# A change to a kernel

A Trainium2 kernel in raw Bass. Each change is traced through the code before it is run; then its result is given, and at the end why.

## The inputs

From the reference program:

~~~python
D_MODEL = 1024
BATCH = 1
SEQ = 512
DEPTH = 2
N_MIXERS = 2
ALPHA = (2 * DEPTH) ** 0.25
BETA = (8 * DEPTH) ** -0.25
LN_EPS = 1e-5
N_A = (DEPTH + 1) // 2
N_B = DEPTH // 2
D_FF = 2816
ML_HEADS = 4
ML_DQK = D_MODEL // (2 * ML_HEADS)
ML_DV = D_MODEL // ML_HEADS
ML_QK = ML_HEADS * ML_DQK
ML_PROJ = 2 * ML_QK + 2 * D_MODEL + 4 * ML_HEADS
CHUNK = 64
HEAD_DIM = 64
N_Q_HEADS = D_MODEL // HEAD_DIM
N_KV_HEADS = 4
GROUP = N_Q_HEADS // N_KV_HEADS
WINDOW = 128
BLOCK = 128
AT_PROJ = (N_Q_HEADS + 2 * N_KV_HEADS) * HEAD_DIM
MASK_VALUE = -1e30
HG_HEADS = 4
HG_DIM = 128
HG_WIDTH = HG_HEADS * HG_DIM
HG_CHUNK = 64
NSA_HEADS = 8
NSA_KV_HEADS = 2
NSA_GROUP = NSA_HEADS // NSA_KV_HEADS
NSA_DIM = 64
NSA_WIDTH = NSA_HEADS * NSA_DIM
NSA_KV_WIDTH = NSA_KV_HEADS * NSA_DIM
CMP_LEN = 32
CMP_STRIDE = 16
CMP_HIDDEN = 256
SLC_LEN = 64
SLC_TOP = 16
SLC_QBLOCK = 32
WINDOW_2 = 512
SWA_QBLOCK = 128
N_BRANCH = 3
MIX_WIDTH = HG_WIDTH + NSA_WIDTH
ROPE_THETA = 10000.0
def setup_inputs(seed=0):
    out = dict(first_inputs(seed))
    for name, value in second_inputs(seed + 1).items():
        if name != "x":
            out[name + "_2"] = value
    return out
def setup_inputs(seed=0):
    import zlib
    import numpy as np
    out = dict(_drawn_inputs(seed))
    spreads = {}
    factors = {'ml_norm_g': 8.0,
     'at_sink': 8.0,
     'hg_lb_logits_2': 8.0,
     'q_gain_2': 7.082,
     'k_gain_2': 7.718,
     'cmp_pe_k_2': 7.852}
    for name, (base, spread) in spreads.items():
        noise = np.random.default_rng([zlib.crc32(name.encode()), seed]).standard_normal(out[name].shape)
        drawn = base * np.exp(spread * noise) if base else spread * noise
        out[name] = __import__('jax').numpy.asarray(drawn.astype(out[name].dtype))
    for name, factor in factors.items():
        out[name] = (out[name] * factor).astype(out[name].dtype)
    return out
~~~

## The kernel

This version passes the check below. Parts that the changes do not touch are left out, as marked.

~~~python
from contextlib import ExitStack
import numpy as np
import concourse.bass as bass
from concourse import mybir
P = 128
T = 512
D = 1024
KD = D // P
FF = 2816
KF = FF // P
ALPHA = 4 ** 0.25
LN_EPS = 1e-5
RMS_EPS = 1e-6
NEG = -1e30
UT = 8
NRAW = 5
NW = 4
NLD = 4
AHEAD = 2
ALU = mybir.AluOpType
ACT = mybir.ActivationFunctionType
AX = mybir.AxisListType.X
F32 = mybir.dt.float32
F32R = mybir.dt.float32r
U32 = mybir.dt.uint32
V_LNG, V_LNB = 0, 48
V_EPS = 96
V_GB = 100
V_MNG = 104
V_SINK = 112
V_LB = 128
V_HGN = 144
V_QG, V_KG = 146, 148
V_NM, V_NF = 156, 172
V_N = 192
def lay_tables():
    p = np.arange(P)[:, None]
    f = np.arange(P)[None, :]
    one = np.ones((P, P), np.float32)
    causal = np.where(f >= p, 0.0, NEG)
    acausal = np.where(f <= p, 0.0, NEG)
    t = {"ident": (p == f), "mean1024": one / 1024}
    for h in (16, 8, 4, 2, 1):
        t[f"lv{h}"] = (p // (2 * h) == f // (2 * h)) & (p % (2 * h) < h) & (f % (2 * h) >= h)
    t["mean128"] = one / 128
    t["keep"] = np.broadcast_to((np.arange(T) % P != 0)[None, :], (P, T))
    t["le"] = acausal
    rot = np.zeros((P, P))
    for i in range(P):
        if i % 64 < 32:
            rot[i + 32, i] = -1.0
        else:
            rot[i - 32, i] = 1.0
    t["rot"] = rot
    t["mean64"] = (p // 64 == f // 64) / 64.0
    ends = np.arange(31) * 16 + 31
    tok = np.arange(4)[None, :, None] * P + p[:, :, None]
    seen = np.zeros((P, 4, 32), bool)
    seen[:, :, :31] = ends[None, None, :] <= tok
    t["cneg"] = np.where(seen, 0.0, NEG).reshape(P, P)
    t["cone"] = seen.reshape(P, P).astype(np.float32)
    half = 32
    freqs = np.float32(10000.0) ** (-np.arange(half, dtype=np.float32) / np.float32(half))
    ang = np.arange(T, dtype=np.float32)[None, :] * freqs[np.arange(P) % half][:, None]
    t["cos"] = np.cos(ang.astype(np.float32))
    t["sin"] = np.sin(ang.astype(np.float32))
    t["mle"] = acausal
    t["mge"] = causal
    t["one"] = one
    t["mean256"] = one / 256
    kj = np.arange(3 * P)[None, :]
    rel = p - kj + P
    t["dist"] = np.where(np.abs(rel) <= P, np.abs(rel), 1e30)
    return {k: np.ascontiguousarray(v, np.float32) for k, v in t.items()}
def table_spans():
    at, spans = 0, {}
    for k, v in lay_tables().items():
        spans[k] = (at, v.shape[1])
        at += v.shape[1]
    return spans, at
SPANS, TABLE_N = table_spans()
MARKS = []
class Queue:
    def __init__(self, sem):
        self.sem = sem
        self.n = 0
        self.items = []
        self.seen = {}
    def wait(self, waits):
        for w in waits:
            if w is None:
                continue
            if isinstance(w, (list, tuple)) and not (len(w) == 2 and isinstance(w[0], str)):
                self.wait(w)
                continue
            sem, value = w
            if self.seen.get(sem, 0) < value:
                self.seen[sem] = value
                self.items.append(("wait", sem, value))
    def put(self, fn, waits, signal=True):
        self.wait(waits)
        if not signal:
            self.items.append(("do", fn, None))
            return None
        self.n += 1
        self.items.append(("do", fn, self.sem))
        return (self.sem, self.n)
    def play(self, eng, sems):
        for kind, a, b in self.items:
            if kind == "wait":
                eng.wait_ge(sems[a], b)
            else:
                ins = a(eng)
                if b is not None:
                    ins.then_inc(sems[b], 1)
class Vec(Queue):
    def tt(self, out, a, b, op, *w):
        return self.put(lambda e: e.tensor_tensor(out, a, b, op), w)
    def ts(self, out, a, s1, op0, *w, s2=None, op1=None):
        if op1 is None:
            return self.put(lambda e: e.tensor_scalar(out, a, s1, None, op0), w)
        return self.put(lambda e: e.tensor_scalar(out, a, s1, s2, op0, op1), w)
    def stt(self, out, a, s, b, op0, op1, *w):
        return self.put(lambda e: e.scalar_tensor_tensor(out=out, in0=a, scalar=s, in1=b, op0=op0, op1=op1), w)
    def copy(self, out, a, *w):
        return self.put(lambda e: e.tensor_copy(out, a), w)
    def recip(self, out, a, *w):
        return self.put(lambda e: e.reciprocal(out, a), w)
    def scan(self, out, a, b, op0, op1, *w):
        return self.put(lambda e: e.tensor_tensor_scan(out, a, b, 0.0, op0, op1), w)
    def maxneg(self, out, a, *w):
        return self.put(lambda e: e.tensor_reduce(out, a, AX, ALU.max, negate=True), w)
    def pick(self, out, mask, a, *w):
        return self.put(lambda e: e.copy_predicated(out, mask, a), w)
    def fill(self, out, v, *w):
        return self.put(lambda e: e.memset(out, v), w)
class Act(Queue):
    def act(self, out, a, func, *w, scale=1.0, bias=0.0, total=None):
        if total is None:
            return self.put(lambda e: e.activation(out, a, func, bias=bias, scale=scale), w)
        return self.put(lambda e: e.activation(out, a, func, bias=bias, scale=scale, accum_out=total), w)
    def copy(self, out, a, *w):
        return self.put(lambda e: e.activation(out, a, ACT.Copy), w)
class Pe(Queue):
    def mm(self, out, l, r, start, stop, *w, signal=False):
        return self.put(lambda e: e.matmul(out, l, r, start=start, stop=stop), w, signal)
    def turn(self, out, a, ident, *w, signal=False):
        return self.put(lambda e: e.transpose(out, a, ident), w, signal)
class Buf:
    def __init__(self, ap):
        self.ap = ap
        self.free = []
def f32(ap):
    return ap.bitcast(F32)
def interleave(main, side, ratio):
    owed = 0.0
    for _ in main:
        owed += ratio
        while owed >= 1.0:
            owed -= 1.0
            if next(side, "end") == "end":
                owed = -1e9
    for _ in side:
        pass
def run_all(g):
    for _ in g:
        pass
def build(nc, xin, wst, vec, tab, mats_in, out, plan):
    with ExitStack() as ctx:
        def sem(name):
            return ctx.enter_context(nc.semaphore(name))
        def sb(name, shape, dt=F32, scope=ctx):
            return scope.enter_context(nc.sbuf_tensor(name, shape, dt))
        sems = {k: sem("s_" + k) for k in ("pe", "dve", "act", "pool", "out")}
        for i in range(NLD):
            sems[f"ld{i}"] = sem(f"s_ld{i}")
        for i in range(NRAW):
            sems[f"raw{i}"] = sem(f"s_raw{i}")
        pe, dve, act, pool = Pe("pe"), Vec("dve"), Act("act"), Vec("pool")
        sp = Queue("sp")
        ps = ctx.enter_context(nc.psum_tensor("ps", [P, 8, 512], F32))
        bank = [Buf(ps[:, i, :]) for i in range(8)]
        raw = [sb(f"raw{i}", [P, UT * P]) for i in range(NRAW)]
        whi = [sb(f"whi{i}", [P, UT * P], F32R) for i in range(NW)]
        wlo = [sb(f"wlo{i}", [P, UT * P], F32R) for i in range(NW)]
        xr = sb("xr", [P, KD, T])
        xh = sb("xh", [P, KD, T], F32R)
        xl = sb("xl", [P, KD, T], F32R)
        vc = sb("vc", [P, V_N])
        res = sb("res", [P, 2 * P])
        tmp = [Buf(sb(f"tmp{i}", [P, T])[:, :]) for i in range(5)]
        ident, mean1024 = res[:, 0:P], res[:, P:2 * P]
        def table(tile, first, last=None):
            a = SPANS[first][0]
            z = sum(SPANS[last or first])
            return load(tile, tab[:, a:z])
        loads = [0]
        def load(dst, src, *w):
            i, n = loads[0] % NLD, loads[0] // NLD
            loads[0] += 1
            sp.wait([w, (f"ld{i}", 16 * n) if n else None])
            sp.items.append(("dma", lambda e: e.dma_start(dst, src), f"ld{i}"))
            return (f"ld{i}", 16 * (n + 1))
        n_units = wst.shape[0]
        unit = [0]
        prepared = [0]
        ready = {}
        spent = {}
        rawfree = {}
        def prep(u):
            if u >= n_units:
                return
            r, s = u % NRAW, u % NW
            sp.wait([rawfree.get(u - NRAW)])
            sp.items.append(("dma", lambda e: e.dma_start(raw[r][:, :], wst[u, :, :]), f"raw{r}"))
            landed = (f"raw{r}", 16 * (u // NRAW + 1))
            prepared[0] = u + 1
            return landed
        landed = {}
        fetched = [0]
        def fetch(u):
            while fetched[0] <= u and fetched[0] < n_units:
                landed[fetched[0]] = prep(fetched[0])
                fetched[0] += 1
        split_n = [0]
        def split(u):
            while split_n[0] <= u and split_n[0] < n_units:
                v = split_n[0]
                fetch(v + NRAW - 1)
                r, s = v % NRAW, v % NW
                a = act.copy(whi[s][:, :], raw[r][:, :], landed[v], spent.get(v - NW))
                d = dve.tt(wlo[s][:, :], raw[r][:, :], f32(whi[s][:, :]), ALU.subtract, landed[v], a, spent.get(v - NW))
                ready[v] = [a, d]
                rawfree[v] = d
                split_n[0] += 1
        tile_n = [0]
        def gemm(kt, hi, lo, out, waits, *w, first=True, last=True, n=None):
            tok = None
            for k in range(kt):
                u, j = divmod(tile_n[0], UT)
                need = []
                if j == 0 or k == 0:
                    split(u + AHEAD)
                    need = ready[u]
                s = u % NW
                wh, wl = whi[s][:, j * P:(j + 1) * P], wlo[s][:, j * P:(j + 1) * P]
                a = first and k == 0
                b = last and k == kt - 1
                pe.mm(out, wh, hi(k), a, False, need, waits(k), *(w if k == 0 else ()))
                pe.mm(out, wh, lo(k), False, False)
                tok = pe.mm(out, wl, hi(k), False, b, signal=(j == UT - 1 or k == kt - 1))
                if j == UT - 1:
                    spent[u] = tok
                tile_n[0] += 1
                if k % UT in st["ticks"]:
                    tick()
            return tok
        def pair(b0, b1):
            u = tile_n[0] // UT
            split(u + 1 + AHEAD)
            toks = [None, None]
            for k in range(KD):
                for i, b in enumerate((b0, b1)):
                    s = (u + i) % NW
                    wh, wl = whi[s][:, k * P:(k + 1) * P], wlo[s][:, k * P:(k + 1) * P]
                    pe.mm(b.ap, wh, xh[:, k, :], k == 0, False, ready[u + i], st["x"][k], b.free)
                    pe.mm(b.ap, wh, xl[:, k, :], False, False)
                    toks[i] = pe.mm(b.ap, wl, xh[:, k, :], False, k == KD - 1, signal=(k == KD - 1))
                if k in st["ticks"]:
                    tick()
            spent[u], spent[u + 1] = toks
            tile_n[0] += 2 * UT
            st["xused"] = toks[1]
            tick()
            return toks
        pending = []
        def spawn(g, now=False):
            if now:
                next(g, None)
            pending.append(g)
        def tick():
            for g in list(pending):
                if next(g, "end") == "end":
                    pending.remove(g)
        def drain():
            while pending:
                tick()
        def take(free):
            while not free:
                yield
            return free.pop(0)
        st = {"xr": [None] * KD, "x": [[] for _ in range(KD)], "xused": None, "ticks": (3,)}
        rot = [0]
        def next_bank(k=4):
            b = bank[rot[0] % k]
            rot[0] += 1
            return b
        def xk(k):
            return st["x"][k]
        def project(b):
            t = gemm(KD, lambda k: xh[:, k, :], lambda k: xl[:, k, :], b.ap, xk, b.free)
            st["xused"] = t
            tick()
            return t
        xs = xin.rearrange("(k p) t -> p k t", p=P)
        fetch(0)
        xt = [load(xr[:, 0:4, :], xs[:, 0:4, :]), load(xr[:, 4:8, :], xs[:, 4:8, :])]
        fetch(1)
        c0 = [load(vc[:, :], vec), table(res[:, :], "ident", "mean1024")]
        for k in range(KD):
            a = act.copy(xh[:, k, :], xr[:, k, :], xt[k // 4])
            d = dve.tt(xl[:, k, :], xr[:, k, :], f32(xh[:, k, :]), ALU.subtract, a)
            st["x"][k] = [a, d]
            st["xr"][k] = d
            if k == 1:
                split(1)
        dve.wait([c0])
        act.wait([c0])
        pe.wait([c0])
        def prescale():
            for k in range(KD):
                st["xr"][k] = pool.ts(xr[:, k, :], xr[:, k, :], ALPHA, ALU.mult, st["xr"][k], s2=1.0, op1=ALU.mult)
        class Norm:
            def __init__(self, square):
                self.square = square
                self.acc = tmp[4]
                self.tok = None
            def add(self, k, t):
                z = xr[:, k, :]
                if self.square:
                    if k == 0:
                        self.tok = act.act(self.acc.ap, z, ACT.Square, t, self.acc.free)
                    else:
                        s = tmp[k % 2]
                        a = act.act(s.ap, z, ACT.Square, t, s.free)
                        self.tok = pool.tt(self.acc.ap, self.acc.ap, s.ap, ALU.add, a, self.tok)
                        s.free = [self.tok]
                elif k == 0:
                    self.tok = pool.put(lambda e: e.tensor_copy(self.acc.ap, z), [t, self.acc.free])
                else:
                    self.tok = pool.tt(self.acc.ap, self.acc.ap, z, ALU.add, t, self.tok)
        def layer_norm(nm, l, scale_next):
            b = next_bank()
            m = pe.mm(b.ap, mean1024, nm.acc.ap, True, True, nm.tok, b.free, signal=True)
            nm.acc.free = [m]
            b2 = next_bank()
            t = None
            dt = []
            for k in range(KD):
                d = dve.tt(xr[:, k, :], xr[:, k, :], b.ap, ALU.subtract, m, st["xr"][k])
                dt.append(d)
                s = tmp[k % 2]
                a = act.act(s.ap, xr[:, k, :], ACT.Square, d, s.free)
                t = pe.mm(b2.ap, mean1024, s.ap, k == 0, k == KD - 1, a, b2.free if k == 0 else None, signal=True)
                s.free = [t]
            b.free = [dt[-1]]
            sd, rc = tmp[2], tmp[3]
            a = act.act(sd.ap, b2.ap, ACT.Sqrt, t, sd.free, bias=vc[:, V_EPS:V_EPS + 1])
            b2.free = [a]
            r = dve.recip(rc.ap, sd.ap, a, rc.free)
            sd.free = [r]
            for k in range(KD):
                g, o = vc[:, V_LNG + 8 * l + k:V_LNG + 8 * l + k + 1], vc[:, V_LNB + 8 * l + k:V_LNB + 8 * l + k + 1]
                n = dve.tt(xr[:, k, :], xr[:, k, :], rc.ap, ALU.mult, r)
                a = act.act(xh[:, k, :], xr[:, k, :], ACT.Identity, n, st["xused"], scale=g, bias=o)
                y = dve.ts(xr[:, k, :], xr[:, k, :], g, ALU.mult, a, n, s2=o, op1=ALU.add)
                d = dve.tt(xl[:, k, :], xr[:, k, :], f32(xh[:, k, :]), ALU.subtract, y, st["xused"])
                st["x"][k] = [a, d]
                st["xr"][k] = d
            rc.free = [d]
            if scale_next:
                prescale()
        def rms_norm(nm, col):
            b = next_bank()
            m = pe.mm(b.ap, mean1024, nm.acc.ap, True, True, nm.tok, b.free, signal=True)
            nm.acc.free = [m]
            sd, rc = tmp[2], tmp[3]
            a = act.act(sd.ap, b.ap, ACT.Sqrt, m, sd.free, bias=vc[:, V_EPS + 1:V_EPS + 2])
            b.free = [a]
            r = dve.recip(rc.ap, sd.ap, a, rc.free)
            sd.free = [r]
            for k in range(KD):
                g = vc[:, col + k:col + k + 1]
                s = tmp[k % 2]
                n = dve.tt(s.ap, xr[:, k, :], rc.ap, ALU.mult, r, st["xr"][k], s.free)
                a = act.act(xh[:, k, :], s.ap, ACT.Copy, n, st["xused"], scale=g)
                d = dve.stt(xl[:, k, :], s.ap, g, f32(xh[:, k, :]), ALU.mult, ALU.subtract, a, n, st["xused"])
                s.free = [d]
                st["x"][k] = [a, d]
            rc.free = [d]
        def residual(k, b, t, by, nm):
            d = dve.stt(xr[:, k, :], b.ap, by, xr[:, k, :], ALU.mult, ALU.add, t, st["xr"][k])
            b.free = [d]
            st["xr"][k] = d
            if nm is not None:
                nm.add(k, d)
        mem_free = []
        def ffn(by, nm):
            scope = ExitStack()
            hh = sb(f"hh{unit[0]}", [P, KF, T], F32R, scope)
            hl = sb(f"hl{unit[0]}", [P, KF, T], F32R, scope)
            unit[0] += 1
            free = list(mem_free)
            hready = []
            for j in range(KF):
                bg, bu = next_bank(), next_bank()
                tg, tu = pair(bg, bu)
                s, h = tmp[j % 2], tmp[2 + j % 2]
                a = act.act(s.ap, bg.ap, ACT.Silu, tg, s.free)
                d = dve.tt(h.ap, s.ap, bu.ap, ALU.mult, a, tu, h.free)
                bg.free, bu.free, s.free = [a], [d], [d]
                a = act.copy(hh[:, j, :], h.ap, d, free)
                d = dve.tt(hl[:, j, :], h.ap, f32(hh[:, j, :]), ALU.subtract, a, free)
                h.free = [d]
                hready.append([a, d])
            for f in range(KD):
                b = next_bank()
                t = gemm(KF, lambda k: hh[:, k, :], lambda k: hl[:, k, :], b.ap, lambda k: hready[k], b.free)
                residual(f, b, t, by, nm)
            mem_free[:] = [t]
            scope.close()
        def out_proj(nm):
            bs = [next_bank(), next_bank()]
            for f, t in enumerate(pair(*bs)):
                residual(f, bs[f], t, 1.0, nm)
            for f in range(2, KD):
                b = next_bank()
                t = project(b)
                residual(f, b, t, 1.0, nm)
        def to_tokens(dst, src, b, *w):
            for i in range(4):
                t = pe.turn(b.ap[:, i * P:(i + 1) * P], src[:, i * P:(i + 1) * P], ident, *(list(w) + b.free if i == 0 else []), signal=(i == 3))
            c = dve.copy(dst, b.ap.rearrange("p (i f) -> p i f", i=4), t)
            b.free = [c]
            return t, c
        def mark(name):
            MARKS.append((name, sum(x[0] == "do" for x in pe.items)))
        def fence(last=None):
            if last is None:
                last = [(q.sem, q.n) for q in (pe, act, dve, pool) if q.n]
            for q in (pe, act, dve, pool, sp):
                q.wait(list(last))
        def col(c, n=1, rows=slice(0, P)):
            return vc[rows, c:c + n]
        def over(ap, n):
            return ap[:, None, :].broadcast_to([ap.shape[0], n, ap.shape[1]])
        def along(ap, n):
            return ap[:, :, None].broadcast_to([ap.shape[0], ap.shape[1], n])
        def zeros(places):
            for x in places:
                t = pool.fill(x, 0.0, (pool.sem, pool.n))
            return t
        def store_parts(k, src, *w):
            a = act.copy(xh[:, k, :], src, *w)
            d = dve.tt(xl[:, k, :], src, f32(xh[:, k, :]), ALU.subtract, a, *w)
            st["x"][k] = [a, d]
            return d
        def mlstm():
            fence(mem_free)
            scope = ExitStack()
            def bufs(name, n, shape):
                return [Buf(sb(f"m{name}{i}", shape, F32, scope)) for i in range(n)]
            qb, kb, vb = bufs("q", 2, [P, T]), bufs("k", 2, [P, T]), bufs("v", 2, [P, 4, 2 * P])
            og = sb("mo", [P, 8, T], F32, scope)
            hs = sb("mh", [P, 8, T], F32, scope)
            tb = sb("mtb", [P, 4 * P], F32, scope)
            le, ge, one, mean256 = (tb[:, i * P:(i + 1) * P] for i in range(4))
            ct = table(tb[:, :], "mle", "mean256")
            rows = [sb(f"mr{i}", [64, T], F32, scope) for i in range(3)]
            nM, nm, fx = (r[:, :] for r in rows)
            at = sb("mat", [P, 4 * 64], F32, scope)
            nb, nkb, eb = bufs("n", 2, [P, T]), bufs("nk", 2, [P, T]), bufs("e", 2, [P, T])
            wt, pt = bufs("w", 2, [P, T]), bufs("p", 2, [P, T])
            banks, temps = bank[2:8], tmp[0:5]
            done = {}
            st["ticks"] = (2, 5)
            def gates(b, t):
                four = []
                for _ in range(4):
                    four.append((yield from take(temps)))
                g, f, e1, e2 = (x.ap for x in four)
                a = act.act(g, b.ap, ACT.Identity, t, [x.free for x in four], bias=col(V_GB))
                b.free = [a]
                d = dve.copy(f[0:64, :], g[64:128, :], a)
                yield
                a = act.act(e1[0:64, :], f[0:64, :], ACT.Abs, d)
                a = act.act(e2[0:64, :], e1[0:64, :], ACT.Exp, a, scale=-1.0)
                d = dve.ts(e2[0:64, :], e2[0:64, :], 1.0, ALU.add, a)
                a = act.act(e1[0:64, :], e2[0:64, :], ACT.Ln, d)
                d = dve.stt(f[0:64, :], f[0:64, :], 0.0, e1[0:64, :], ALU.min, ALU.subtract, a)
                d1 = dve.fill(e2[0:64, :], 1.0)
                yield
                dve.scan(e1[0:32, :], e2[0:32, :], f[0:32, :], ALU.mult, ALU.add, d, d1)
                d = dve.scan(e1[32:64, ::-1], e2[32:64, :], f[32:64, ::-1], ALU.mult, ALU.add)
                d = dve.tt(fx, g[0:64, :], e1[0:64, :], ALU.subtract, d)
                dve.scan(f[0:32, :], fx[0:32, :], fx[0:32, :], ALU.max, ALU.max, d)
                d = dve.scan(f[32:64, ::-1], fx[32:64, ::-1], fx[32:64, ::-1], ALU.max, ALU.max)
                d = dve.ts(nM, f[0:64, :], -1.0, ALU.mult, d, s2=1.0, op1=ALU.mult)
                r = dve.tt(nm, nM, e1[0:64, :], ALU.subtract, d)
                for x in four:
                    x.free = [r]
# ... lines 502 to 505 left out
                for i in range(4):
                    t = pe.turn(b.ap[:, i * 64:(i + 1) * 64], fx[:, i * P:(i + 1) * P], ident[0:64, 0:64], r, b.free, signal=True)
                done["at"] = act.copy(at[:, :], b.ap[:, 0:256], t)
                b.free = [done["at"]]
                banks.append(b)
                done["rows"] = r
                spawn(bound(0, 0))
            def bound(h, r):
                n = 2 * h + r
                one_row = ident[0:64, 32 * r + h:32 * r + h + 1].broadcast_to([64, P])
                m, nk, e = nb[n % 2], nkb[n % 2], eb[n % 2]
                b = yield from take(banks)
# ... lines 518 to 523 left out
                banks.append(b)
                blocks = lambda x: x.rearrange("p (i f) -> p i f", i=4)
                d = dve.tt(blocks(nk.ap[:, :]), blocks(m.ap[:, :]), over(ge if r == 0 else le, 4), ALU.add, a, nk.free, ct)
                done["b", n] = (a, a2, d)
            def mix(h):
                need = [("q", h), ("k", h), ("v", h, 0), ("v", h, 1), "at"]
                while any(x not in done for x in need):
                    yield
                q, k, v = qb[h % 2], kb[h % 2], vb[h % 2]
                for r in range(2):
                    n = 2 * h + r
                    while ("b", n) not in done:
                        yield
                    if n < 7:
                        spawn(bound((n + 1) // 2, (n + 1) % 2))
                    a, a2, d = done["b", n]
                    m, e, nk = nb[n % 2], eb[n % 2], nkb[n % 2]
                    acc = None
                    for i, s in enumerate(range(4) if r == 0 else range(3, -1, -1)):
                        lo, hi = (s * P, T) if r == 0 else (0, (s + 1) * P)
                        b = yield from take(banks)
                        w, p = wt[i % 2], pt[i % 2]
                        t = pe.mm(b.ap[:, lo:hi], k.ap[:, s * P:(s + 1) * P], q.ap[:, lo:hi], True, True, b.free, done["q", h], done["k", h], signal=True)
                        bias = at[:, s * 64 + 32 * r + h:s * 64 + 32 * r + h + 1]
                        x = act.act(w.ap[:, s * P:(s + 1) * P], nk.ap[:, s * P:(s + 1) * P], ACT.Exp, d, done["at"], w.free, bias=bias)
                        olo, ohi = ((s + 1) * P, T) if r == 0 else (0, s * P)
                        if ohi > olo:
                            x = act.act(w.ap[:, olo:ohi], m.ap[:, olo:ohi], ACT.Exp, bias=bias)
                        y = dve.tt(p.ap[:, lo:hi], b.ap[:, lo:hi], w.ap[:, lo:hi], ALU.mult, x, t, p.free)
                        w.free = b.free = [y]
                        banks.append(b)
                        yield
                        if acc is None:
                            acc = []
                            for _ in range(3):
                                acc.append((yield from take(banks)))
                        for c in range(3):
                            l = one if c == 2 else v.ap[:, s, c * P:(c + 1) * P]
                            t = pe.mm(acc[c].ap[:, lo:hi], l, p.ap[:, lo:hi], i == 0, i == 3, y, ct, done["v", h, c % 2],
                                      acc[c].free if i == 0 else None, signal=(c == 2))
                        p.free = [t]
                    nk.free = m.free = [x]
                    if r == 1:
                        q.free = k.free = v.free = [t]
                    spawn(finish(h, r, acc, e, a2, t))
                    yield
            def finish(h, r, acc, e, a2, t):
                s1 = yield from take(temps)
                x = act.act(s1.ap, acc[2].ap, ACT.Abs, t, s1.free)
                acc[2].free = [x]
                banks.append(acc[2])
                y = dve.tt(s1.ap, s1.ap, e.ap[:, :], ALU.max, x, a2)
                e.free = [y]
                y = dve.recip(s1.ap, s1.ap, y)
                for c in range(2):
                    o = hs[:, 2 * h + c, :]
                    if r == 0:
                        y2 = dve.tt(o, acc[c].ap, s1.ap, ALU.mult, y)
                        done["h", 2 * h + c] = y2
                        acc[c].free = [y2]
                    else:
                        s = yield from take(temps)
                        y2 = dve.tt(s.ap, acc[c].ap, s1.ap, ALU.mult, y, s.free)
                        acc[c].free = [y2]
                        g = pool.tt(o, o, s.ap, ALU.add, y2, done["h", 2 * h + c])
                        s.free = [g]
                        temps.append(s)
# ... lines 591 to 594 left out
                yield
                banks.extend(acc[0:2])
                if r == 0:
                    return
                yield
                b = yield from take(banks)
                w = [done["h", 2 * h], done["h", 2 * h + 1]]
                pe.mm(b.ap, mean256, hs[:, 2 * h, :], True, False, w, b.free)
                t = pe.mm(b.ap, mean256, hs[:, 2 * h + 1, :], False, True, signal=True)
                ss = []
                for c in range(2):
                    d = dve.tt(hs[:, 2 * h + c, :], hs[:, 2 * h + c, :], b.ap, ALU.subtract, t)
                    s = yield from take(temps)
                    ss.append(s)
                    a = act.act(s.ap, hs[:, 2 * h + c, :], ACT.Square, d, s.free)
                b.free = [d]
                yield
                for c in range(2):
                    t = pe.mm(b.ap, mean256, ss[c].ap, c == 0, c == 1, a, b.free, signal=True)
                s, s2 = ss
                s2.free = [t]
                temps.append(s2)
# ... lines 617 to 624 left out
                temps.append(s)
            def copied(b, t, dst, scale, key):
                done[key] = act.act(dst.ap[:, :], b.ap, ACT.Copy, t, dst.free, scale=scale)
                b.free = [done[key]]
# ... lines 629 to 666 left out
        def window():
# ... lines 668 to 704 left out
            def first(n):
                t, i = units[n]
                j0, j1 = max(0, i - 1), min(3, i + 1)
                for g in range(2):
                    b = bank[2 * (n % 2) + g]
                    x = pe.mm(b.ap[:, 0:(j1 - j0 + 1) * P], q[:, t, i * P:(i + 1) * P],
                              kz[:, g, t // 4, j0 * P:(j1 + 1) * P], True, True, b.free, signal=True)
                stage[n] = x
            def second(n):
# ... lines 714 to 730 left out
                stage[n] = act.act(es, es, ACT.Exp, d2)
            def scale(n):
                t, i = units[n]
                w = (min(3, i + 1) - max(0, i - 1) + 1) * P
# ... lines 735 to 785 left out
        class Hgrn:
            def __init__(self, l, hres, scope, banks, temps):
                self.l, self.hres, self.banks, self.temps = l, hres, banks, temps
                def bufs(name, n, shape):
                    return [Buf(sb(f"h{name}{l}{i}", shape, F32, scope)) for i in range(n)]
                self.q, self.k, self.b = bufs("q", 2, [P, T]), bufs("k", 2, [P, T]), bufs("b", 2, [P, T])
                self.v = bufs("v", 2, [P, 4, P])
                self.x, self.qe, self.ke = bufs("x", 3, [P, T]), bufs("qe", 2, [P, T]), bufs("ke", 2, [P, T])
                self.ad, self.ao = bufs("ad", 2, [P, T]), bufs("ao", 1, [P, 6 * P])
                tb = sb(f"htb{l}", [P, 6 * P + T], F32, scope)
                self.lbs = lbs = sb(f"hlb{l}", [P, 48], F32, scope)
                self.ct = table(tb[:, :], "lv16", "keep")
                self.keep = tb[:, 6 * P:]
                self.mask = {h: tb[:, i * P:(i + 1) * P].bitcast(U32) for i, h in enumerate((16, 8, 4, 2, 1))}
                self.mask[0] = ident.bitcast(U32)
                self.mean128 = tb[:, 5 * P:6 * P]
                l0, l1 = col(V_LB, 4), col(V_LB + 4, 4)
                self.c = c = [lbs[:, 4 * i:4 * i + 4] for i in range(8)]
                d = dve.tt(c[0], l0, l1, ALU.max)
                d = dve.tt(c[1], l0, c[0], ALU.subtract, d)
                d = dve.tt(c[2], l1, c[0], ALU.subtract, d)
                a = act.act(lbs[:, 4:12], lbs[:, 4:12], ACT.Exp, d)
                d = dve.tt(c[3], c[1], c[2], ALU.add, a)
                d = dve.recip(c[3], c[3], d)
                d = dve.tt(c[4], c[1], c[3], ALU.mult, d)
                d = dve.tt(c[5], c[2], c[3], ALU.mult, d)
                d = dve.tt(c[5], c[4], c[5], ALU.add, d)
                d = dve.tt(c[6], c[4 + l], c[4], ALU.subtract, d)
                self.lb_ok = dve.ts(c[7], c[6], -1.0, ALU.mult, d, s2=1.0, op1=ALU.add)
                self.chain = [dve.fill(x.ap[:, :], 0.0) for x in self.ad]
                self.off = [None] * 4
                self.count = [0] * 4
                self.done = {}
            def project(self, h):
                q, k, bb, v = self.q[h % 2], self.k[h % 2], self.b[h % 2], self.v[h % 2]
                bs = [next_bank(2), next_bank(2)]
                ts = pair(*bs) if h == 0 else (project(bs[0]), project(bs[1]))
                b, t = bs[0], ts[0]
                a = act.act(q.ap[:, :], b.ap, ACT.Silu, t, q.free)
                self.done["q", h] = a
                b.free = [a]
                b, t = bs[1], ts[1]
                a = act.act(bb.ap[:, :], b.ap, ACT.Sigmoid, t, bb.free)
                b.free = [a]
                d = dve.ts(bb.ap[:, :], bb.ap[:, :], self.c[7][:, h:h + 1], ALU.mult, a, self.lb_ok, s2=self.c[6][:, h:h + 1], op1=ALU.add)
                self.done["k", h] = dve.ts(k.ap[:, :], bb.ap[:, :], -1.0, ALU.mult, d, k.free, s2=1.0, op1=ALU.add)
                b = next_bank(2)
                t = project(b)
                a = act.act(bb.ap[:, :], bb.ap[:, :], ACT.Ln, self.done["k", h])
                self.done["b", h] = dve.scan(bb.ap[:, :], self.keep, bb.ap[:, :], ALU.mult, ALU.add, a, self.ct)
                spawn(transposed(v, v.ap[:, :, :], b, t, self.banks, self.temps, self.done, ("v", h)), now=True)
                b = next_bank(2)
                t = project(b)
                self.done["g", h] = act.act(self.hres[:, h, :], b.ap, ACT.Silu, t)
                b.free = [self.done["g", h]]
                spawn(self.mix(h))
# ... lines 842 to 902 left out
            def between(self, h, x, x2):
# ... lines 904 to 923 left out
                K = lambda i: ek.ap[:, i * P:(i + 1) * P]
                Q = lambda i: qq.ap[:, i * P:(i + 1) * P]
# ... lines 926 to 987 left out
            def __init__(self, l, scope, early, banks, temps):
                self.l, self.banks, self.temps = l, banks, temps
                self.q = sb(f"nq{l}", [P, 4, T], F32, scope)
                self.kz = sb(f"nk{l}", [P, 2, 2, T], F32, scope)
                self.vt = sb(f"nv{l}", [P, 2, 4, P], F32, scope)
                tb = sb(f"ntb{l}", [P, 5 * P + 2 * T], F32, scope)
                self.mats = sb(f"nm{l}", [P, 2, 160], F32, scope)
                self.kc = sb(f"nkc{l}", [P, 2, 32], F32, scope)
                self.zero = zeros([x for g in range(2) for x in (self.kz[64 - 64 * g:128 - 64 * g, g, :, :], self.kc[64 - 64 * g:128 - 64 * g, g, :])])
                self.vcm = sb(f"nvc{l}", [32, P], F32, scope)
                self.gt = sb(f"ng{l}", [P, 4, 24], F32, scope)
                self.st1 = sb(f"ns{l}", [P, 80], F32, scope)
                self.le, self.rotm, self.mean64, self.cneg, self.cone = (tb[:, i * P:(i + 1) * P] for i in range(5))
                self.ct = [table(tb[:, :], "le", "sin"), load(self.mats[:, :, :], mats_in[l].rearrange("c p n -> p c n"))]
                self.cos, self.sin = tb[:, 5 * P:5 * P + T], tb[:, 5 * P + T:]
                self.xx = sb(f"nx{l}", [P, 16, 62], F32, early)
                self.xxh = sb(f"nxh{l}", [P, 16, 62], F32R, early)
                self.xxl = sb(f"nxl{l}", [P, 16, 62], F32R, early)
                self.hid = sb(f"nh{l}", [P, 2, 62], F32, early)
                self.cc = sb(f"nc{l}", [P, 2, T], F32, early)
                self.qg = dve.ts(self.st1[:, 0:1], col(V_QG + l), 0.125, ALU.mult, s2=1.0, op1=ALU.mult)
                self.done = {}
# ... lines 1010 to 1057 left out
            def plain(self, c):
                b = next_bank(2)
                t = project(b)
                self.done["c", c] = act.copy(self.cc[:, c, :], b.ap, t)
                b.free = [self.done["c", c]]
            def key(self, c):
                b = next_bank(2)
                t = project(b)
                spawn(self.freed(b, [self.kz[64 * g:64 * g + 64, g, c, :] for g in range(2)], col(V_KG + 4 * self.l + 1 + c), t, ("k", c)), now=True)
            def query(self, c):
                b = next_bank(2)
                t = project(b)
                spawn(self.freed(b, self.q[:, c, :], self.st1[:, 0:1], t, ("q", c)), now=True)
            def freed(self, b, dst, gain, t, key):
                s = yield from take(self.temps)
                a = act.copy(s.ap, b.ap, t, s.free)
                b.free = [a]
                yield from self.head_norm(dst, s.ap, gain, self.cos, self.sin, T, a, s, self.temps, key)
            def value(self, c):
                b = next_bank(2)
                t = project(b)
                spawn(transposed(Buf(None), self.vt[:, c, :, :], b, t, self.banks, self.temps, self.done, ("v", c)), now=True)
            def gates(self):
                b = next_bank(2)
                t = project(b)
                spawn(self.gate_task(b, t), now=True)
# ... lines 1084 to 1135 left out
        def attend(o, scope):
# ... lines 1137 to 1180 left out
            def first(n):
                t, g, i = units[n]
                for br in range(2):
                    b = bank[2 * (n % 2) + br]
                    stage[n] = pe.mm(b.ap[:, 0:(i + 1) * P], q[:, t, i * P:(i + 1) * P],
                                     kz[:, g, br, 0:(i + 1) * P], True, True, b.free, signal=True)
            def second(n):
# ... lines 1188 to 1200 left out
                stage[n] = a
            def scale(n):
                t, g, i = units[n]
                head = t + 4 * g
# ... lines 1205 to 1336 left out
        for k in range(KD):
            sp.wait([st["xr"][k]])
            sp.items.append(("dma", lambda e, k=k: e.dma_start(outs[:, k, :], xr[:, k, :]), "out"))
        sp.items.append(("wait", "out", 16 * KD))
        block = ctx.enter_context(nc.Block())
        @block.sync
        def _(e):
            for kind, a, b in sp.items:
                if kind == "wait":
                    e.wait_ge(sems[a], b)
                else:
                    a(e).then_inc(sems[b], 16)
        @block.tensor
        def _(e):
            pe.play(e, sems)
        @block.vector
        def _(e):
            dve.play(e, sems)
        @block.scalar
        def _(e):
            act.play(e, sems)
        @block.gpsimd
        def _(e):
            pool.play(e, sems)
PLAN = [("scale",), ("ffn_ln", 0, True), ("mlstm", 1), ("ffn_ln", 2, True), ("ffn_ln", 3, True), ("window", 4),
# ... lines 1362 to 1372 left out
def head_pairs(order, dim=64):
    return np.concatenate([np.arange(h * dim, (h + 1) * dim) for h in order])
WIN_ORDER = [h for t in range(8) for h in ((t % 4) + 8 * (t // 4), (t % 4) + 4 + 8 * (t // 4))]
NSA_ORDER = [h for t in range(4) for h in (t, 4 + t)]
def stream(inp, plan):
    parts = []
    def ffn(w_in, w_out):
        w = columns(w_in).reshape(2, KF, KD, P, P)
        parts.append(w.transpose(1, 0, 2, 3, 4).reshape(-1, P, P))
        parts.append(columns(w_out))
# ... lines 1383 to 1386 left out
        elif step[0] in ("ffn_rms", "ffn_end"):
# ... lines 1388 to 1420 left out
def vectors(inp):
    v = np.zeros((P, V_N), np.float32)
    def put(at, a):
        a = np.asarray(a).reshape(-1, P)
        v[:, at:at + a.shape[0]] = a.T
# ... lines 1426 to 1433 left out
    for l in range(2):
        put(V_LB + 4 * l, inp["hg_lb_logits_2"][l])
        v[:, V_HGN + l] = inp["hg_gnorm_2"][l]
        v[:, V_QG + l] = np.tile(inp["q_gain_2"][l], 2)
        for b in range(3):
            v[:, V_KG + 4 * l + b] = np.tile(inp["k_gain_2"][l, b], 2)
# ... lines 1440 to 1442 left out
def small_mats(inp):
    m = np.zeros((2, 2, P, 32 + 128), np.float32)
    for l in range(2):
        for i, n in enumerate("kv"):
            m[l, i, :, :32] = np.tile(inp[f"cmp_pe_{n}_2"][l].T, (2, 1))
            m[l, i, :, 32:] = inp[f"cmp_w2_{n}_2"][l].reshape(2, P, 64).transpose(1, 0, 2).reshape(P, 128)
    return m
def arrange(inp, plan, x):
    t = lay_tables()
    return {
        "in_x": np.ascontiguousarray(np.asarray(x).reshape(T, D).T),
        "in_w": stream(inp, plan),
        "in_vec": vectors(inp),
        "in_tab": np.concatenate([t[k] for k in SPANS], axis=1),
        "in_mat": small_mats(inp),
    }
def kernel(**inputs):
# ... lines 1460 to 1466 left out
    args = [nc.dram_tensor(k, a.shape, _mybir.dt.float32, kind="ExternalInput").ap() for k, a in arrays.items()]
    args.append(nc.dram_tensor("out_0", [D, T], _mybir.dt.float32, kind="ExternalOutput").ap())
# ... lines 1469 to 1472 left out
~~~

## The check

Each version is built for the chip and then run in the instruction-level simulator with its race detector on. The run must end, and the outputs must be finite and agree with the reference within bounds. A version can fail by a data race, a semaphore race, a deadlock, NaN or inf, wrong values, a read of memory that it has not written, or a refusal by the build. The simulator fills memory that was never written with NaN and refuses most reads of bytes that still belong to an earlier tile.

## Change 1, to the kernel above

~~~diff
--- before.py
+++ after.py
@@ -16,6 +16,7 @@
 NRAW = 5
 NW = 4
 NLD = 4
+NC = 5
 AHEAD = 2
 ALU = mybir.AluOpType
 ACT = mybir.ActivationFunctionType
@@ -39,7 +40,7 @@
     one = np.ones((P, P), np.float32)
     causal = np.where(f >= p, 0.0, NEG)
     acausal = np.where(f <= p, 0.0, NEG)
-    t = {"ident": (p == f), "mean1024": one / 1024}
+    t = {"ident": (p == f), "mean1024": one / 1024, "mean640": one / (NC * P)}
     for h in (16, 8, 4, 2, 1):
         t[f"lv{h}"] = (p // (2 * h) == f // (2 * h)) & (p % (2 * h) < h) & (f % (2 * h) >= h)
     t["mean128"] = one / 128
@@ -187,9 +188,9 @@
         xh = sb("xh", [P, KD, T], F32R)
         xl = sb("xl", [P, KD, T], F32R)
         vc = sb("vc", [P, V_N])
-        res = sb("res", [P, 2 * P])
+        res = sb("res", [P, 3 * P])
         tmp = [Buf(sb(f"tmp{i}", [P, T])[:, :]) for i in range(5)]
-        ident, mean1024 = res[:, 0:P], res[:, P:2 * P]
+        ident, mean1024, mean640 = (res[:, i * P:(i + 1) * P] for i in range(3))
         def table(tile, first, last=None):
             a = SPANS[first][0]
             z = sum(SPANS[last or first])
@@ -306,7 +307,7 @@
         fetch(0)
         xt = [load(xr[:, 0:4, :], xs[:, 0:4, :]), load(xr[:, 4:8, :], xs[:, 4:8, :])]
         fetch(1)
-        c0 = [load(vc[:, :], vec), table(res[:, :], "ident", "mean1024")]
+        c0 = [load(vc[:, :], vec), table(res[:, :], "ident", "mean640")]
         for k in range(KD):
             a = act.copy(xh[:, k, :], xr[:, k, :], xt[k // 4])
             d = dve.tt(xl[:, k, :], xr[:, k, :], f32(xh[:, k, :]), ALU.subtract, a)
@@ -323,70 +324,128 @@
         class Norm:
             def __init__(self, square):
                 self.square = square
-                self.acc = tmp[4]
-                self.tok = None
+                self.acc, self.sq = tmp[4], tmp[3]
+                self.tok = self.sqt = None
+                self.b, self.b5, self.b6 = bank[4], bank[5], bank[6]
+                self.centred = False
+            def squared(self, k, t):
+                z = xr[:, k, :]
+                if self.sqt is None:
+                    self.sqt = act.act(self.sq.ap, z, ACT.Square, t, self.sq.free)
+                else:
+                    s = tmp[k % 2]
+                    a = act.act(s.ap, z, ACT.Square, t, s.free)
+                    self.sqt = pool.tt(self.sq.ap, self.sq.ap, s.ap, ALU.add, a, self.sqt)
+                    s.free = [self.sqt]
             def add(self, k, t):
                 z = xr[:, k, :]
                 if self.square:
+                    if k < KD - 1:
+                        self.squared(k, t)
+                elif k < NC:
                     if k == 0:
-                        self.tok = act.act(self.acc.ap, z, ACT.Square, t, self.acc.free)
+                        self.tok = pool.put(lambda e: e.tensor_copy(self.acc.ap, z), [t, self.acc.free])
                     else:
-                        s = tmp[k % 2]
-                        a = act.act(s.ap, z, ACT.Square, t, s.free)
-                        self.tok = pool.tt(self.acc.ap, self.acc.ap, s.ap, ALU.add, a, self.tok)
-                        s.free = [self.tok]
-                elif k == 0:
-                    self.tok = pool.put(lambda e: e.tensor_copy(self.acc.ap, z), [t, self.acc.free])
+                        self.tok = pool.tt(self.acc.ap, self.acc.ap, z, ALU.add, t, self.tok)
+                    if k == NC - 1:
+                        spawn(self.centre())
                 else:
-                    self.tok = pool.tt(self.acc.ap, self.acc.ap, z, ALU.add, t, self.tok)
+                    assert self.centred
+                    self.rest.append(t)
+                    if k < KD - 1:
+                        self.squared(k, t)
+                        spawn(self.summed(k, t))
+                if k == KD - 2:
+                    act.act(vc[:, V_N - 1:V_N], col(V_EPS), ACT.Sqrt)
+                    spawn(self.gathered())
+            def centre(self):
+                yield
+                m = pe.mm(self.b.ap, mean640, self.acc.ap, True, True, self.tok, self.b.free, signal=True)
+                self.acc.free = [m]
+                self.centred = True
+                self.rest = []
+                for k in range(KD):
+                    d = st["xr"][k] = dve.tt(xr[:, k, :], xr[:, k, :], self.b.ap, ALU.subtract, m, st["xr"][k])
+                    if k < NC:
+                        self.squared(k, d)
+                self.b.free = [d]
+            def summed(self, k, t):
+                pe.mm(self.b6.ap, mean1024, xr[:, k, :], k == NC, False, t, self.b6.free)
+                yield
+            def gathered(self):
+                yield
+                pe.mm(self.b5.ap, mean1024, self.sq.ap, True, False, self.sqt, self.b5.free)
         def layer_norm(nm, l, scale_next):
-            b = next_bank()
-            m = pe.mm(b.ap, mean1024, nm.acc.ap, True, True, nm.tok, b.free, signal=True)
-            nm.acc.free = [m]
-            b2 = next_bank()
-            t = None
-            dt = []
-            for k in range(KD):
-                d = dve.tt(xr[:, k, :], xr[:, k, :], b.ap, ALU.subtract, m, st["xr"][k])
-                dt.append(d)
-                s = tmp[k % 2]
-                a = act.act(s.ap, xr[:, k, :], ACT.Square, d, s.free)
-                t = pe.mm(b2.ap, mean1024, s.ap, k == 0, k == KD - 1, a, b2.free if k == 0 else None, signal=True)
-                s.free = [t]
-            b.free = [dt[-1]]
-            sd, rc = tmp[2], tmp[3]
-            a = act.act(sd.ap, b2.ap, ACT.Sqrt, t, sd.free, bias=vc[:, V_EPS:V_EPS + 1])
-            b2.free = [a]
-            r = dve.recip(rc.ap, sd.ap, a, rc.free)
-            sd.free = [r]
+            drain()
+            last = KD - 1
+            t = st["xr"][last]
+            s, e2, rc, b5, b6 = tmp[0], tmp[2], tmp[3], nm.b5, nm.b6
+            m6 = pe.mm(b6.ap, mean1024, xr[:, last, :], False, True, t, signal=True)
+            a = act.act(s.ap, xr[:, last, :], ACT.Square, t, s.free)
+            m5 = pe.mm(b5.ap, mean1024, s.ap, False, True, a, signal=True)
+            s.free = [m5]
+            a = act.act(e2.ap, b6.ap, ACT.Square, m6, e2.free)
+            cen = [None] * KD
+            def centre(k):
+                cen[k] = dve.tt(xr[:, k, :], xr[:, k, :], b6.ap, ALU.subtract, m6, st["xr"][k])
+            centre(0)
+            d = dve.tt(rc.ap, b5.ap, e2.ap, ALU.subtract, a, m5)
+            b5.free = e2.free = [d]
+            a = act.act(e2.ap, rc.ap, ACT.Sqrt, d, bias=vc[:, V_EPS:V_EPS + 1])
+            centre(1)
+            r = dve.recip(rc.ap, e2.ap, a)
+            e2.free = [r]
             for k in range(KD):
                 g, o = vc[:, V_LNG + 8 * l + k:V_LNG + 8 * l + k + 1], vc[:, V_LNB + 8 * l + k:V_LNB + 8 * l + k + 1]
-                n = dve.tt(xr[:, k, :], xr[:, k, :], rc.ap, ALU.mult, r)
-                a = act.act(xh[:, k, :], xr[:, k, :], ACT.Identity, n, st["xused"], scale=g, bias=o)
-                y = dve.ts(xr[:, k, :], xr[:, k, :], g, ALU.mult, a, n, s2=o, op1=ALU.add)
-                d = dve.tt(xl[:, k, :], xr[:, k, :], f32(xh[:, k, :]), ALU.subtract, y, st["xused"])
-                st["x"][k] = [a, d]
-                st["xr"][k] = d
-            rc.free = [d]
+                if cen[k] is None:
+                    centre(k)
+                s = tmp[k % 2]
+                n = dve.tt(s.ap, xr[:, k, :], rc.ap, ALU.mult, r, cen[k], s.free)
+                a = act.act(xh[:, k, :], s.ap, ACT.Identity, n, st["xused"], scale=g, bias=o)
+                if k < 2:
+                    y = dve.ts(xr[:, k, :], s.ap, g, ALU.mult, n, s2=o, op1=ALU.add)
+                else:
+                    y = pool.ts(xr[:, k, :], s.ap, g, ALU.mult, n, s2=o, op1=ALU.add)
+                s.free = [a, y]
+                st["x"][k] = [a]
+                cen[k] = (a, y)
+                if k:
+                    low(k - 1, cen)
+            low(last, cen)
+            b6.free = [n]
+            rc.free = [n]
             if scale_next:
                 prescale()
-        def rms_norm(nm, col):
-            b = next_bank()
-            m = pe.mm(b.ap, mean1024, nm.acc.ap, True, True, nm.tok, b.free, signal=True)
-            nm.acc.free = [m]
-            sd, rc = tmp[2], tmp[3]
-            a = act.act(sd.ap, b.ap, ACT.Sqrt, m, sd.free, bias=vc[:, V_EPS + 1:V_EPS + 2])
-            b.free = [a]
-            r = dve.recip(rc.ap, sd.ap, a, rc.free)
+        def low(k, cen):
+            a, y = cen[k]
+            d = dve.tt(xl[:, k, :], xr[:, k, :], f32(xh[:, k, :]), ALU.subtract, y, a, st["xused"])
+            st["x"][k] = [a, d]
+            st["xr"][k] = d
+        def rms_norm(nm, c):
+            drain()
+            last = KD - 1
+            t = st["xr"][last]
+            s, sd, rc, b5 = tmp[0], tmp[2], tmp[3], nm.b5
+            a = act.act(s.ap, xr[:, last, :], ACT.Square, t, s.free)
+            m = pe.mm(b5.ap, mean1024, s.ap, False, True, a, signal=True)
+            s.free = [m]
+            a = act.act(sd.ap, b5.ap, ACT.Sqrt, m, sd.free, bias=vc[:, V_EPS + 1:V_EPS + 2])
+            b5.free = [a]
+            r = dve.recip(rc.ap, sd.ap, a, m)
             sd.free = [r]
-            for k in range(KD):
-                g = vc[:, col + k:col + k + 1]
-                s = tmp[k % 2]
-                n = dve.tt(s.ap, xr[:, k, :], rc.ap, ALU.mult, r, st["xr"][k], s.free)
-                a = act.act(xh[:, k, :], s.ap, ACT.Copy, n, st["xused"], scale=g)
-                d = dve.stt(xl[:, k, :], s.ap, g, f32(xh[:, k, :]), ALU.mult, ALU.subtract, a, n, st["xused"])
-                s.free = [d]
-                st["x"][k] = [a, d]
+            prev = None
+            for k in range(KD + 1):
+                if k < KD:
+                    g = vc[:, c + k:c + k + 1]
+                    s = tmp[k % 2]
+                    n = dve.tt(s.ap, xr[:, k, :], rc.ap, ALU.mult, r, st["xr"][k], s.free)
+                    a = act.act(xh[:, k, :], s.ap, ACT.Copy, n, st["xused"], scale=g)
+                if prev is not None:
+                    j, ps_, pg, pa = prev
+                    d = dve.stt(xl[:, j, :], ps_.ap, pg, f32(xh[:, j, :]), ALU.mult, ALU.subtract, pa, st["xused"])
+                    ps_.free = [d]
+                    st["x"][j] = [pa, d]
+                prev = (k, s, g, a)
             rc.free = [d]
         def residual(k, b, t, by, nm):
             d = dve.stt(xr[:, k, :], b.ap, by, xr[:, k, :], ALU.mult, ALU.add, t, st["xr"][k])
@@ -413,20 +472,25 @@
                 d = dve.tt(hl[:, j, :], h.ap, f32(hh[:, j, :]), ALU.subtract, a, free)
                 h.free = [d]
                 hready.append([a, d])
+            if nm is not None:
+                st["ticks"] = (1, 3, 5)
             for f in range(KD):
                 b = next_bank()
                 t = gemm(KF, lambda k: hh[:, k, :], lambda k: hl[:, k, :], b.ap, lambda k: hready[k], b.free)
                 residual(f, b, t, by, nm)
+            st["ticks"] = (3,)
             mem_free[:] = [t]
             scope.close()
         def out_proj(nm):
             bs = [next_bank(), next_bank()]
             for f, t in enumerate(pair(*bs)):
                 residual(f, bs[f], t, 1.0, nm)
+            st["ticks"] = (1, 3, 5)
             for f in range(2, KD):
                 b = next_bank()
                 t = project(b)
                 residual(f, b, t, 1.0, nm)
+            st["ticks"] = (3,)
         def to_tokens(dst, src, b, *w):
             for i in range(4):
                 t = pe.turn(b.ap[:, i * P:(i + 1) * P], src[:, i * P:(i + 1) * P], ident, *(list(w) + b.free if i == 0 else []), signal=(i == 3))
~~~

### Trace

1. The hunks, in order.
- `NC = 5`.
- Table `mean640` (1/640) inserted after `mean1024`; later `SPANS` shift by 128 columns.
- `res` grows to `[P, 3 * P]`; the `c0` load runs to `mean640`.
- `Norm`: `acc` = `tmp[4]`, `sq` = `tmp[3]`, fixed banks 4, 5, 6; generators `centre`, `summed`, `gathered`; a `Sqrt` into `vc[:, 191]`.
- `layer_norm`: closes the groups in `b6` and `b5`, centres with `b6`, uses `tmp[0..3]`; `y` moves to GpSimd for k ≥ 2; new `low`.
- `rms_norm`: closes `b5`; the `xl` write is delayed by one trip.
- `ffn`, `out_proj`: ticks `(1, 3, 5)` in the output loops.

2. Tables and space. `table` takes its spans by name, and `ident`, `mean1024`, `mean640` are adjacent: 384 columns, matching `res`. PE has `pe.wait([c0])` before any use. During `ffn`, bytes per partition: raw 20480, `whi`/`wlo` 32768, `xr`/`xh`/`xl` 49152, `tmp` 10240, `vc` 768, `res` 1536, `hh`/`hl` 90112, total 205056. The Trainium skill, SBUF — State Buffer, gives about 208 KiB usable, so about 7800 bytes remain. The second-layer scopes are partly left out and cannot be summed.

3. Does `assert self.centred` hold? First case is `("ffn_ln", 0, True)`. `residual(4, ...)` calls `add(4)`, which spawns `centre`. The gemm for f = 5 ticks at k = 1 (runs to `yield`) and k = 3 (runs the body, `centred = True`). `add(5)` comes after that gemm. In `out_proj`, `project` has KD = 8 and the same ticks at 1 and 3. The assert holds in both.

4. `centre`. `m` reads `acc` after `self.tok`, the last GpSimd add; each add waits on the previous `self.tok`, so all GpSimd reads of `xr[:, 0..4, :]` are complete before `m` signals. The DVE subtractions wait `m` and `st["xr"][k]`; for k = 5..7 that token is the `prescale` one, and `residual(5..7)` then waits on the new `d`. Bank 4 is read by DVE only, and `next_bank()` uses banks 0..3, so the open gemm group sits in another bank. `squared(0, d)` writes `tmp[3]` after `self.sq.free`, set by `h.free = [d]` in `ffn` (j = 21 gives `tmp[3]`). k = 1..4 alternate `tmp[1]`, `tmp[0]`, each behind `s.free = [self.sqt]`. Ordered throughout.

5. Accumulation groups and arithmetic. `b6`: `summed(5)` has start `k == NC` true, issued at the first tick of gemm 6; `summed(6)` at the first tick of gemm 7; `m6` adds chunk 7 with stop. `b5`: `gathered` starts at the second tick of gemm 7, after `self.sqt` (squares of chunks 0..6); `m5` adds chunk 7. One group per bank. After subtracting the mean of the first 640 features, chunks 0..4 sum to zero per token, so chunks 5..7 over 1024 give the remaining mean, and `b5 - b6²` is the variance. The values are right.

6. Readers of `b6` after `m6`. The lines are:
`a = act.act(e2.ap, b6.ap, ACT.Square, m6, e2.free)`
`centre(0)`, that is `dve.tt(xr[:, k, :], xr[:, k, :], b6.ap, ALU.subtract, m6, st["xr"][k])`
`d = dve.tt(rc.ap, b5.ap, e2.ap, ALU.subtract, a, m5)`
Does anything order the ScalarE read of bank 6 against the VectorE read in `centre(0)`? The ACT instruction waits `m6` and `e2.free`, an old DVE token from `ffn`. `centre(0)` waits `m6` and `st["xr"][0]`, the DVE token from `Norm.centre`. Its DVE neighbour before it is `residual(7)`, which waits on PE and DVE only. The first DVE wait on `a` is in `d`, one instruction later. ACT's neighbour before it, the `Square` of `xr[:, 7, :]`, waits the same `t` as `m6` and carries no link to `centre(0)`. So one PE increment releases both reads, each over all 128 partitions and 512 columns of bank 6. The Trainium skill, PSUM — Partial Sum Buffer, states that two engines on the same bank and quadrant at once raise a collision error, ScalarE read against VectorE read included, with wrong data for the readers. The old code read `b` from DVE only and `b2` from ACT only. This is an unordered PSUM bank conflict, in the first `layer_norm`.

7. Rest of `layer_norm`. `centre(1)` stands on the DVE queue behind the wait on `a` taken for `d`, so it and k = 2..7 are clear of the ACT read. `centre(0)` overwrites `xr[:, 0, :]`, read earlier by ACT in `squared(0, d)`; PE waited `self.sqt` in `gathered` before issuing `m6`, and that chain covers the read. `xr[:, 5, :]` and `xr[:, 6, :]` are read by the unsignalled `summed` matmuls; the Trainium skill, TensorE: Matmul & The Clock Gate, says matmuls finish in program order, so `m6` covers them. By the same order `m5` covers the `gathered` read of `tmp[3]` before `d` writes `rc`. The `Sqrt` waits `d`, `recip` waits its `a`.

8. Normalise loop. k = 0: `n` writes `tmp[0]` after `s.free = [m5]`. k = 2: `n` waits `[a, y]` of k = 0; `wait` recurses since the first item is a tuple. `pool.ts` touches SBUF only (`xr`, `tmp`, `vc` pointers) and waits `n`, which has read `xr[:, k, :]` and follows `dve.wait([c0])`. `low(k - 1)` waits `y`, `a`, `st["xused"]`; `low(last, cen)` finishes k = 7. `b6.free = [n]`: the last `n` waits `cen[7]`, the last reader of bank 6. Each access has its wait.

9. The extra `Sqrt` reads `vc[:, 96]` after `act.wait([c0])` and writes column 191, which no printed line reads. Successive writes lie a whole norm apart, linked through `r` and the later DVE tokens that ACT waits on.

10. `rms_norm`. `b5` is read by ACT alone, after `m`. `recip` waits `a` and `m`. At k = 1 the `stt` for j = 0 sets `tmp[0].free`, which `n` at k = 2 waits on. At k = 8 only j = 7 is issued and `rc.free` takes it. The `stt` waits `pa`, which waited `n`. Nothing is open here.

11. Banks 4..6 and `tmp[3]`, `tmp[4]` are shared with the mixers; the lines setting their last `free` tokens are partly left out, and those uses come after the first `layer_norm`.

12. Weighing. The printed lines give no ground for a build refusal or a deadlock, and the arithmetic holds. The one open place is step 6: two engines read bank 6 with no semaphore between them, unordered on every schedule and released by the same increment, at the first `layer_norm`. The forecast is a PSUM bank conflict; a pass would need the detector to accept read against read across engines.

Verdict before the run: it fails with a data race (chance of passing: 17 in 100).

### Result

The version failed with a data race.

~~~text
PsumBankConflict: PSUM bank conflict (core 0): Activation READ(ps) and the earlier DVE READ(ps) both use PSUM bank 6, partitions 0-31, and nothing orders them: the earlier instruction is DVE instruction #137 and engine Activation is only synchronized with DVE instructions through #136.
Prior Instruction I-18407 : DVE TensorTensor wait:S[s_pe]>=74 out=[dt.float32@xr_set:[[4096, 128], [1, 512]]] in=[dt.float32@xr_set:[[4096, 128], [1, 512]], dt.float32@ps_set+3072:[[4096, 128], [1, 512]]] op=AluOpType.subtract  update:S[s_dve]++1
Current Instruction I-24067 : ACT Activation wait:S[s_pe]>=74 out=[dt.float32@tmp2_set:[[512, 128], [1, 512]]] in=[dt.float32@ps_set+3072:[[4096, 128], [1, 512]], 0, 1, 0] func=ActivationFunctionType.Square  update:S[s_act]++1
~~~

## Trying a fix

Step 6 found this fault: DVE #137 is `centre(0)`, the ACT `Square` writes `e2` in `tmp2`, and both read bank 6 behind `s_pe` >= 74. Moving `centre(0)` behind `d`, which waits for that `Square`, orders them. No other printed place shows this slip.

~~~diff
--- before.py
+++ after.py
@@ -389,8 +389,8 @@
             def centre(k):
                 cen[k] = dve.tt(xr[:, k, :], xr[:, k, :], b6.ap, ALU.subtract, m6, st["xr"][k])
-            centre(0)
             d = dve.tt(rc.ap, b5.ap, e2.ap, ALU.subtract, a, m5)
             b5.free = e2.free = [d]
             a = act.act(e2.ap, rc.ap, ACT.Sqrt, d, bias=vc[:, V_EPS:V_EPS + 1])
+            centre(0)
             centre(1)
             r = dve.recip(rc.ap, e2.ap, a)
~~~

DVE reaches both centring instructions only after the wait that `d` takes on `a`, so every DVE read of bank 6 follows the ACT read. The `Sqrt` beside them touches only SBUF. No wait cycle, buffer or arithmetic step is added. The remaining risk is a second fault that the first hid, most likely in the later mixers, whose left-out lines share banks 4 to 6 and the temporaries. Chance of passing: 79 in 100.

The patched version passed the check.

The run confirms that placing `centre(0)` after `d` ends the conflict, and no second fault shows (simulator only; the patched version was not run on a chip). The patch cures the fault and keeps the rest of the change. It gives up the overlap of `centre(0)` with the ScalarE `Square` of `b6`, and puts `centre(0)` behind `d` as well. The forecast's risk in the mixers was a guess at left-out lines, and no fault showed there.

## Why change 1 failed

The rule comes from the Trainium skill, PSUM — Partial Sum Buffer: two engines on one bank × quadrant at once collide, read against read included. That page reports status 1004 and mostly wrong read data when such reads overlap, so a run of the failing version on a chip could return wrong data. In the earlier `layer_norm`, `b` was read by DVE alone and `b2` by ACT alone.

The trace in hindsight. Step 6 decided it and holds. Step 4 is wrong in one detail: in this first norm the squares of k = 1 and 2 wait on the `s.free` that `ffn` set to `[d]`, and only those of k = 3 and 4 wait on `[self.sqt]`; the order still holds. The byte sum of step 2 recounts to 205056, with about 7800 left. The doubt of step 12, whether the detector accepts read against read across engines, is settled: it refuses. Step 11 and the second-layer space in step 2 rested on left-out lines; the patched version, which differs only in the place of `centre(0)`, meets no checker fault there. The trace named no second fault.

To carry over. When a change lets two engines access one PSUM bank in the same 32-partition quadrant, reads included, check that a chain of waits puts one access behind the completion of the other. A shared wait on the producing matmul does not order two readers.
